# A change to a kernel

A Trainium2 kernel in raw Bass. Each change is traced through the code before it is run; then its result is given, and at the end why.

## The inputs

From the reference program:

~~~python
D_MODEL = 1024
BATCH = 1
SEQ = 512
DEPTH = 1
CHUNK = 64
D_MIX = D_MODEL
SSD_HEADS = 8
SSD_HEAD_DIM = 64
SSD_INNER = SSD_HEADS * SSD_HEAD_DIM
SSD_GROUPS = 2
SSD_STATE = 128
CONV_WIDTH = 4
SSD_CONV_DIM = SSD_INNER + 2 * SSD_GROUPS * SSD_STATE
ATT_HEADS = 8
ATT_HEAD_DIM = 64
ATT_INNER = ATT_HEADS * ATT_HEAD_DIM
Q_BLOCK = 128
N_EXPERT_GROUPS = 4
EXPERTS_PER_GROUP = 4
N_EXPERTS = N_EXPERT_GROUPS * EXPERTS_PER_GROUP
TOP_K = 2
D_FF_EXPERT = 512
DEEPNORM_ALPHA = (2.0 * DEPTH) ** 0.25
DEEPNORM_BETA = (8.0 * DEPTH) ** -0.25
LN_EPS = 1e-5
RMS_EPS = 1e-5
IN_SIZES = (SSD_INNER, SSD_CONV_DIM, SSD_HEADS, ATT_INNER, ATT_INNER, ATT_INNER, ATT_HEADS)
D_IN_PROJ = SSD_INNER + SSD_CONV_DIM + SSD_HEADS + 3 * ATT_INNER + ATT_HEADS
DEPTH_2 = 2
N_MIXERS = 2
N_ATTN_LAYERS = (DEPTH_2 + 1) // 2
N_RWKV_LAYERS = DEPTH_2 // 2
DA_HEADS = 8
DA_HEAD_DIM = D_MODEL // (2 * DA_HEADS)
DA_QBLOCK = 128
RW_HEAD = 64
RW_HEADS = D_MODEL // RW_HEAD
RW_GN_EPS = 64e-5
def setup_inputs(seed=0):
    out = dict(first_inputs(seed))
    for name, value in second_inputs(seed + 1).items():
        if name != "x":
            out[name + "_2"] = value
    return out
def setup_inputs(seed=0):
    import zlib
    import numpy as np
    out = dict(_drawn_inputs(seed))
    spreads = {}
    factors = {'conv_b': 3.993,
     'router_group_b': 5.462,
     'router_expert_b': 5.397,
     'attn_subln_g_2': 6.278,
     'rw_w1_2': 8.0,
     'rw_w2_2': 8.0,
     'rw_a0_2': 5.613,
     'rw_k_k_2': 8.0,
     'rw_k_a_2': 8.0,
     'rw_lnx_g_2': 22.646,
     'rw_lnx_b_2': 23.475,
     'moe_rg_b_2': 6.131,
     'moe_re_b_2': 6.286}
    for name, (base, spread) in spreads.items():
        noise = np.random.default_rng([zlib.crc32(name.encode()), seed]).standard_normal(out[name].shape)
        drawn = base * np.exp(spread * noise) if base else spread * noise
        out[name] = __import__('jax').numpy.asarray(drawn.astype(out[name].dtype))
    for name, factor in factors.items():
        out[name] = (out[name] * factor).astype(out[name].dtype)
    return out
~~~

## The kernel

This version passes the check below. Parts that the changes do not touch are left out, as marked.

~~~python
from contextlib import ExitStack
import numpy as np
import concourse.bass as bass
from concourse import mybir
F32 = mybir.dt.float32
I32 = mybir.dt.int32
U32 = mybir.dt.uint32
ALU = mybir.AluOpType
ACT = mybir.ActivationFunctionType
AX = mybir.AxisListType.X
P = 128
T = 512
D = 1024
NT = T // P
NK = D // P
CH = 512
# ... lines 17 to 22 left out
HD = 64
# ... lines 24 to 53 left out
def build(nc, a, out, stop=None):
    ctx = ExitStack()
    with ctx:
# ... lines 57 to 68 left out
        ps = ctx.enter_context(nc.psum_tensor("ps", [P, 8, 512], F32))
# ... lines 70 to 72 left out
        ident, mask_qk, mask_sq, before, ones, low_ts, low_st, upto_st = (const(n) for n in range(8))
# ... lines 74 to 127 left out
        for n, ws in enumerate((
# ... lines 129 to 135 left out
        def chunk_dst(src, n):
            return slot(n % SLOTS).rearrange("p (k n) -> p k n", k=src.shape[1])
# ... lines 138 to 147 left out
        def expert_src(l, e, kind):
            return (gate_src, up_src, down_src)[kind][l][bass.ds(e, 1), :, :].rearrange("e (k p) n -> p (e k) n", p=P)
        def load_expert_chunk(eng, l, e, j, n):
            src = expert_src(l, e, kinds(n - j)[j])
            eng.dma_start(chunk_dst(src, n), src).then_inc(arrived[n % SLOTS].sem, 16)
# ... lines 153 to 162 left out
        def transpose_stage(src, dst):
            t0 = tr.take(NK)
            with nc.Block() as block:
                @block.tensor
                def _(pe):
                    for k in range(NK):
                        for j in range(NT):
                            ins = pe.transpose(ps[:, k, j * P:(j + 1) * P], src(j, k), ident)
                        ins.then_inc(tr.sem, 1)
                @block.scalar
                def _(act):
                    for k in range(0, NK, 2):
                        act.wait_ge(tr.sem, t0 + k + 1)
                        act.activation(dst[:, k, :], ps[:, k, :], ACT.Copy)
                @block.vector
                def _(dve):
                    for k in range(1, NK, 2):
                        dve.wait_ge(tr.sem, t0 + k + 1)
                        dve.tensor_copy(dst[:, k, :], ps[:, k, :])
# ... lines 182 to 220 left out
        def turn_tile(pe, j, n0):
            wait_tile(pe, j, n0)
            for c in range(2):
                for k in range(4):
                    at = (4 * c + k) * P
                    ins = pe.transpose(ps[:, 2 * j + c, k * P:(k + 1) * P], x_tok[:, j, at:at + P], ident)
                ins.then_inc(tr.sem, 1)
        def take_tile(act, j, n0):
            for c in range(2):
                act.wait_ge(tr.sem, n0["tr"] + 2 * j + c + 1)
                ins = act.activation(xT[:, 4 * c:4 * c + 4, j * P:(j + 1) * P],
                                     ps[:, 2 * j + c, :].rearrange("p (k t) -> p k t", k=4), ACT.Copy)
            return ins
        def norm_bases(turned):
            return {"stat": stat.take(NT), "sq": sq.take(NT), "scaled": scaled.take(NT), "ln_done": ln_done.take(NT - 1),
                    "tr": tr.take(2 * NT if turned else 0)}
# ... lines 237 to 246 left out
        def load_router(pool, l):
            NR, wr, brow = router_at(l)
            def load(dst, src):
                pool.dma_start(dst, src).then_inc(router_in.sem, 16)
            link = Chain(pool, pool_chain)
            link(pool.memset(router_mem, 0.0))
            with nc.allow_non_contiguous_dma("router columns"):
                if l == 0:
# ... lines 255 to 257 left out
                    load(brow[:, 0:4], a["router_group_b"][0].unsqueeze(0))
                    load(brow[:, 4:NR], a["router_expert_b"][0].rearrange("g e -> (g e)").unsqueeze(0))
                else:
                    load(wr[:, :, 0:4], a["moe_rg_w_2"][l - 1].rearrange("(k p) g -> p k g", p=P))
                    load(wr[:, :, 4:NR], a["moe_re_w_2"][l - 1].rearrange("(k p) e -> p k e", p=P))
                    load(brow[:, 0:4], a["moe_rg_b_2"][l - 1].unsqueeze(0))
                    load(brow[:, 4:NR], a["moe_re_b_2"][l - 1].unsqueeze(0))
# ... lines 265 to 331 left out
        def start_stage():
            l0, z0 = x_loaded.take(16), consts.take(1)
            with nc.Block() as block:
# ... lines 335 to 340 left out
                def _(act):
                    def load(dst, src):
                        act.dma_start(dst, src).then_inc(mixer_params.sem, 16)
                    act.wait_ge(consts.sem, z0 + 1)
                    wk, b_in = w_in.rearrange("(k p) n -> p k n", p=P), a["b_in"][0]
                    with nc.allow_non_contiguous_dma("narrow columns"):
# ... lines 347 to 350 left out
                        load(brow[:, 0:T], b_in[O_Z:O_Z + T].unsqueeze(0))
                        load(brow[:, T:2 * T], b_in[O_V:O_V + T].unsqueeze(0))
                        load(bgate[0:HEADS, :], b_in[O_DT:O_DT + HEADS].unsqueeze(1))
                        load(bgate[F_ROW:F_ROW + HEADS, :], b_in[O_F:O_F + HEADS].unsqueeze(1))
# ... lines 355 to 357 left out
                def _(pool):
# ... lines 359 to 367 left out
                    for m, v in ((ident, 0.0), (mask_qk, 0.0), (mask_sq, 0.0), (before, 1.0), (ones, 1.0),
# ... lines 369 to 375 left out
                    select(ident, 1.0, ALU.not_equal, 0, -1, 1)
# ... lines 377 to 396 left out
        def in_proj_stage():
# ... lines 398 to 404 left out
            with nc.Block() as block:
# ... lines 406 to 418 left out
                def _(pe):
                    pe.wait_ge(mixer_params.sem, params)
                    pe.transpose(ps[:, 7, 0:P], param_rows, ident).then_inc(tr.sem, 1)
                    for n in range(25):
# ... lines 423 to 426 left out
                        bank = ps[:, n % 8, :]
                        if n == 0:
                            for k in range(NK):
                                ins = pe.matmul(bank[0:64, :], wsmall[:, k, :], xT[:, k, :],
# ... lines 431 to 437 left out
                        if is_tok(c):
                            pe.matmul(bank, ones[0:1, :], brow[:, (c // 5) * T:(c // 5 + 1) * T], start=True, stop=False)
                        for k in range(NK):
                            if is_tok(c):
                                ins = pe.matmul(bank, xT[:, k, j * P:(j + 1) * P], w[:, k, :],
                                                start=False, stop=(k == NK - 1))
                            else:
                                ins = pe.matmul(bank, w[:, k, j * P:(j + 1) * P], xT[:, k, :],
# ... lines 446 to 448 left out
                def _(act):
                    act.wait_ge(tr.sem, t0 + 1)
                    act.activation(param_cols, ps[:, 7, 0:56], ACT.Copy).then_inc(consts.sem, 1)
                    act.wait_ge(consts.sem, c0 + 2)
                    for n in range(25):
                        act.wait_ge(mm.sem, m0 + n + 1)
                        bank = ps[:, n % 8, :]
                        c, j = (n - 1) // 4, (n - 1) % 4
                        if n == 0:
                            ins = act.activation(gate_u, bank[0:64, :], ACT.Identity, bias=bgate, scale=sign)
                        elif c == 0:
                            ins = act.activation(z_s[:, j, :], bank, ACT.Silu)
                        elif c == 5:
                            ins = act.activation(v_tok[:, j, :], bank, ACT.Copy)
                        else:
                            dst = (xbc[:, j, 3:515], xbc[:, 4 + j, 3:515], qT[:, j, :], kT[:, j, :])[c - 1]
                            ins = act.activation(dst, bank, ACT.Identity, bias=bcol[:, 4 * (c - 1) + j:4 * (c - 1) + j + 1])
# ... lines 466 to 502 left out
        def decay_stage():
# ... lines 504 to 506 left out
            with nc.Block() as block:
                @block.gpsimd
                def _(pool):
                    with nc.allow_non_contiguous_dma("one value per partition"):
                        pool.dma_start(coef[0:HEADS, :], a["a_log"][0].unsqueeze(1)).then_inc(loaded.sem, 16)
# ... lines 512 to 515 left out
                def _(act):
# ... lines 517 to 522 left out
                    for j in range(NT):
                        act.wait_ge(tr.sem, t0 + j + 1)
                        act.activation(xs_tok[:, j, :], ps[:, j, :], ACT.Copy).then_inc(act_a.sem, 1)
                @block.vector
                def _(dve):
# ... lines 528 to 536 left out
                    dve.tensor_copy(sel, ident[:, 0:HEADS].unsqueeze(2).to_broadcast([P, HEADS, P]))
# ... lines 538 to 541 left out
                    for j in range(NT):
                        dve.wait_ge(act_a.sem, a0 + 3 + j)
                        dve.tensor_tensor(xdt[:, j, :].rearrange("p (h d) -> p h d", h=HEADS),
                                          xs_tok[:, j, :].rearrange("p (h d) -> p h d", h=HEADS),
                                          gate_u_tok[:, j, 0:HEADS].unsqueeze(2).to_broadcast([P, HEADS, HD]),
# ... lines 547 to 553 left out
                def _(pe):
                    for j in range(NT):
                        for c in range(4):
                            ins = pe.transpose(ps[:, j, c * P:(c + 1) * P], xbc_a[:, c, j * P:(j + 1) * P], ident)
                        ins.then_inc(tr.sem, 1)
                    pe.wait_ge(dve_a.sem, d0 + 1)
                    for j in range(NT):
                        pe.transpose(ps[:, 4, j * 64:(j + 1) * 64], gate_c[:, j * P:(j + 1) * P], ident[0:64, 0:64])
                        ins = pe.transpose(ps[:, 4, 256 + j * 64:256 + (j + 1) * 64], gate_u[:, j * P:(j + 1) * P],
                                           ident[0:64, 0:64])
# ... lines 564 to 570 left out
        def ssd_stage():
# ... lines 572 to 577 left out
            with nc.Block() as block:
# ... lines 579 to 582 left out
                def _(pe):
                    def decays(h):
                        for i in range(NT):
# ... lines 586 to 590 left out
                            pe.matmul(ps[:, i, 0:P], ident, mask_sq, start=True, stop=False)
# ... lines 592 to 660 left out
        def attention_stage(n_comp, q, k, v, dv_head, put, lam=None, forget=False):
            jobs = HEADS * NT
            prob = [[view(xt_mem, (2 * b + c) * T, T) for c in range(2)] for b in range(2)]
            turned = [view(xt_mem, (4 + b) * T, T) for b in range(2)]
# ... lines 665 to 677 left out
            with nc.Block() as block:
                if forget:
# ... lines 680 to 696 left out
                    def _(sp):
                        sp.wait_ge(consts.sem, z0 + 1)
                        sp.dma_start(ybuf.rearrange("(r p) d -> p r d", p=P),
                                     zeros.unsqueeze(1).to_broadcast([P, ybuf.shape[0] // P, D])).then_inc(zeroed.sem, 16)
                        sp.wait_ge(zeroed.sem, zeroed.take(16) + 16)
                @block.tensor
                def _(pe):
                    def scores(n):
# ... lines 705 to 709 left out
                        for lo, hi in ((j * P, (j + 1) * P), (0, j * P))[0:1 + (j > 0)]:
                            parts = [score(n, c)[:, lo:hi] for c in range(n_comp)]
                            if lo == j * P:
                                for part in parts:
                                    pe.matmul(part, ident, mask_qk, start=True, stop=False)
                            for c, part in enumerate(parts):
# ... lines 716 to 724 left out
                    def turn(n):
# ... lines 726 to 731 left out
                        for i in range(n % NT + 1):
                            ins = pe.transpose(ps[:, 4 + n % 2, i * P:(i + 1) * P],
                                               prob[n % 2][0][:, i * P:(i + 1) * P], ident)
                        ins.then_inc(tr.sem, 1)
                    def product(n):
# ... lines 737 to 740 left out
                        for i in range(n % NT + 1):
                            ins = pe.matmul(ps[:, 6 + n % 2, 0:dv_head], turned[n % 2][:, i * P:(i + 1) * P],
# ... lines 743 to 758 left out
                def _(act):
                    def take_faded(h):
                        act.wait_ge(pe_c.sem, f0 + h + 1)
                        act.activation(faded[h % 2], ps[:, 2 + h % 2, :], ACT.Copy).then_inc(ev.sem, 1)
                    if forget:
                        take_faded(0)
                    for s in range(jobs + 2):
# ... lines 766 to 776 left out
                        if 0 <= n:
# ... lines 778 to 780 left out
                            act.activation(turned[n % 2][:, 0:width(n)], ps[:, 4 + n % 2, 0:width(n)], ACT.Copy)\
                               .then_inc(act_b.sem, 1)
                @block.vector
                def _(dve):
                    link = Chain(dve, dve_chain)
                    if forget:
                        dve.tensor_scalar(sel, ident[:, F_ROW:F_ROW + HEADS].unsqueeze(2).to_broadcast([P, HEADS, P]),
# ... lines 788 to 817 left out
        def moe_stage(l, alpha, g_src, b_src, last):
# ... lines 819 to 849 left out
            def bc(v, n):
                return v.unsqueeze(2).to_broadcast([P, v.shape[1], n])
            def mid(v, n):
                return v.unsqueeze(1).to_broadcast([P, n, v.shape[1]])
            m0, d0, a0 = mm.take(1), dve_a.take(3), act_a.take(2)
            ready = consts.take(1)
            with nc.Block() as block:
# ... lines 857 to 878 left out
                def _(dve):
                    link = Chain(dve, dve_chain)
                    def pick_max(dst, tmp, x, m, iota, n):
# ... lines 882 to 885 left out
                        link(dve.tensor_tensor(dst, tmp, bc(first, n), ALU.is_equal))
# ... lines 887 to 892 left out
                    link(dve.tensor_tensor(es.rearrange("p j (g e) -> p j g e", g=G),
                                           el.rearrange("p j (g e) -> p j g e", g=G),
                                           pen.unsqueeze(3).to_broadcast([P, NT, G, EPG]), ALU.add))
# ... lines 896 to 921 left out
                    for n, pk in enumerate((pick1, pick2)):
# ... lines 923 to 938 left out
            def rows_at(g):
                return ybuf[bass.ds(g * BLK, BLK), :].rearrange("r (q n) -> q r n", q=4)
            with nc.Block() as block:
                @block.sync
                def _(sp):
                    def load_third(e):
                        for kind in range(3):
                            src = expert_src(l, e, kind)
                            sp.dma_start(third_at[kind].rearrange("p (k n) -> p k n", k=src.shape[1]), src)\
                              .then_inc(arrived_x[kind].sem, 16)
                    def follow(i, q):
                        sp.wait_ge(s_down, value(sp, bass.ds(3 * i + q + 1, 1)))
# ... lines 951 to 968 left out
                def _(pe):
                    def gather():
                        for j in range(NT):
                            for q, at in enumerate(quarters):
# ... lines 973 to 976 left out
                    def turn_inputs():
                        for h in range(2):
                            ins = pe.transpose(ps[:, 1, h * P:(h + 1) * P], x_rows[:, h, :], ident)
# ... lines 980 to 984 left out
                    def expert(i, q):
# ... lines 986 to 997 left out
                        start, end = value(pe, bass.ds(3 * i + q, 1), 0), value(pe, bass.ds(3 * i + q + 1, 1))
                        with pe.Fori(start, end) as g:
# ... lines 1000 to 1002 left out
                            for k in range(NK):
                                for q, at in enumerate(quarters):
# ... lines 1005 to 1010 left out
                            pe.transpose(ps[:, 3, 0:P], hidden, ident).then_inc(s_hturned, 1)
# ... lines 1012 to 1015 left out
                            for f in range(NT):
                                for q, at in enumerate(quarters):
# ... lines 1018 to 1026 left out
                def _(act):
                    def take_rows():
                        act.activation(x_rows, ps[:, 0, 0:W].rearrange("p (h c) -> p h c", h=2), ACT.Copy).then_inc(s_rows, 1)
# ... lines 1030 to 1045 left out
                    act.activation(spot, eps_ln, ACT.Copy)
# ... lines 1047 to 1080 left out
            with nc.Block() as block:
# ... lines 1082 to 1094 left out
                def _(pool):
                    for j in range(NT):
                        for n, y in enumerate((y1, y2)):
                            pool.indirect_dma_start(out=y[:, j, :], out_offset=None, in_=ybuf,
                                                    in_offset=bass.IndirectOffsetOnAxis(ap=slots_i[:, n, j:j + 1], axis=0))\
# ... lines 1100 to 1104 left out
                def _(act):
                    for j in range(NT):
                        act.activation(x_tok[:, j, :], x_tok[:, j, :], ACT.Copy, scale=alpha).then_inc(act_a.sem, 1)
# ... lines 1108 to 1138 left out
        def qkv_stage():
# ... lines 1140 to 1146 left out
            with nc.Block() as block:
# ... lines 1148 to 1173 left out
                def _(act):
                    act.wait_ge(dve_a.sem, x0 + 1)
                    act.activation(sums, sums, ACT.Exp).then_inc(act_a.sem, 1)
                    for n in range(24):
                        c, j = n // 4, n % 4
                        act.wait_ge(mm.sem, m0 + n + 1)
                        dst = (q2, k2)[c // 2][:, 4 * (c % 2) + j, :] if c < 4 else v2[:, j, (c - 4) * CH:(c - 3) * CH]
                        act.activation(dst, ps[:, n % 8, :], ACT.Copy).then_inc(ev.sem, 1)
# ... lines 1182 to 1190 left out
        def subln_stage():
# ... lines 1192 to 1195 left out
            with nc.Block() as block:
# ... lines 1197 to 1201 left out
                def _(dve):
# ... lines 1203 to 1210 left out
                    link(dve.tensor_tensor(o, o, ms.unsqueeze(2).to_broadcast([P, 32, P]), ALU.mult))
                    dve.tensor_tensor(o, o, subln.unsqueeze(1).to_broadcast([P, 32, P]), ALU.mult)
        rT = view(arena, 0, NK, T)
        k3 = view(arena, NK * T, NK, T)
# ... lines 1215 to 1222 left out
        same_head = small[:, 592:720]
        def rkv_stage():
# ... lines 1225 to 1227 left out
            buf = {"w": view(arena, 2 * NK * T, NK, T), "a": k3}
# ... lines 1229 to 1239 left out
            with nc.Block() as block:
# ... lines 1241 to 1244 left out
                def _(pool):
# ... lines 1246 to 1248 left out
                    link(pool.memset(same_head, 0.0))
                    pool.memset(same_head[0:HD, 0:HD], 1.0)
                    pool.memset(same_head[HD:P, HD:P], 1.0).then_inc(consts.sem, 1)
                @block.vector
                def _(dve):
# ... lines 1254 to 1257 left out
                    for n, name in enumerate(mixes):
# ... lines 1259 to 1265 left out
                def _(pe):
                    pe.wait_ge(mixer_params.sem, l0 + 16 * 11)
                    pe.transpose(ps[:, 7, 0:P], param_rows, ident).then_inc(tr.sem, 1)
                    order = list(mixes)
                    for n, job in enumerate(jobs):
                        if n >= 8:
                            pe.wait_ge(ev.sem, e0 + n - 7)
                        bank = ps[:, n % 8, :]
# ... lines 1274 to 1276 left out
                        if n < 4:
                            w, o = ((w1, bank[0:64, :]), (a1, bank[64:128, :]),
                                    (g1[:, :, 0:P], bank), (g1[:, :, P:GATE_LORA], bank[0:GATE_LORA - P, :]))[n]
                            for k in range(NK):
                                ins = pe.matmul(o, w[:, k, :], xm[:, k, :], start=(k == 0), stop=(k == NK - 1))
                        else:
# ... lines 1283 to 1287 left out
                            for k in range(NK):
                                if name == "v":
                                    ins = pe.matmul(bank, xm[:, k, j * P:(j + 1) * P], w[:, k, :],
                                                    start=(k == 0), stop=(k == NK - 1))
                                else:
                                    ins = pe.matmul(bank, w[:, k, j * P:(j + 1) * P], xm[:, k, :],
# ... lines 1294 to 1296 left out
                def _(act):
                    def load(dst, src):
                        act.dma_start(dst, src).then_inc(mixer_params.sem, 16)
# ... lines 1300 to 1302 left out
                    for n, src in ((K_K, a["rw_k_k_2"][0]), (K_A, a["rw_k_a_2"][0]), (W0, a["rw_w0_2"][0]),
                                   (A0, a["rw_a0_2"][0]), (R_K, r_k)):
                        load(param_rows[(6 + n) * NK:(7 + n) * NK, :], src.rearrange("(k p) -> k p", p=P))
# ... lines 1306 to 1311 left out
                    act.activation(mu, ps[:, 7, 0:6 * NK].rearrange("p (n k) -> p n k", n=6), ACT.Copy)
                    act.activation(par, ps[:, 7, 6 * NK:(6 + N_PAR) * NK].rearrange("p (n k) -> p n k", n=N_PAR), ACT.Copy)\
                       .then_inc(consts.sem, 1)
                    for n, job in enumerate(jobs):
                        act.wait_ge(mm.sem, m0 + n + 1)
                        bank = ps[:, n % 8, :]
                        if n < 4:
                            dst, src, f = ((h_wa[0:64, :], bank[0:64, :], ACT.Tanh), (h_wa[64:128, :], bank[64:128, :], ACT.Copy),
                                           (h_g, bank, ACT.Sigmoid), (h_g2, bank[0:GATE_LORA - P, :], ACT.Sigmoid))[n]
                        else:
                            name, c, j = job
                            src, f = bank, ACT.Copy
                            dst = v3[:, j, c * CH:(c + 1) * CH] if name == "v" else (rT if name == "r" else k3)[:, 4 * c + j, :]
                        act.activation(dst, src, f).then_inc(ev.sem, 1)
        def wkv_stage():
            first = mixer_at[2]
            mem = [slot((first + 2 + n) % SLOTS) for n in range(4)]
            logd, lr, cum, before_d, inv, decay, kk, norm = (view(mem[0], n * T, T) for n in range(8))
            XX = view(mem[1], 0, 8, 2 * P)
            TT = view(mem[1], 16 * P, 8, P)
            QC = view(mem[1], 24 * P, 8, P)
            Z = view(mem[2], 0, 8, P)
            MT = view(mem[2], 8 * P, NC_R, P)
            NN = view(mem[2], 16 * P, NC_R, HD)
            S = view(mem[2], 20 * P, NC_R, HD)
            Y0 = view(mem[2], 24 * P, NT, 2, HD)
            AKM = view(mem[3], 0, 8, 4 * P)
            spare = 3 * NK * T
            keep, rkr, RQ = (view(arena, spare + n * T, T) for n in range(3))
            RH = view(arena, spare + 3 * T, 8, P)
            lora2 = view(arena, spare + 5 * T, 2, P)
            BZ = [view(arena, spare + 5 * T + 2 * P + e * T, T) for e in range(2)]
            KZ = [view(xt_mem, 7 * T, T), view(mem[2], 28 * P, T)]
            tile4 = "p (j t) -> p j t"
            AR = view(xt_mem, 0, NT, 2, P)
            A_T, R_T = AR[:, :, 0, :], AR[:, :, 1, :]
            B_T, K_T = view(xt_mem, 2 * T, T), view(xt_mem, 3 * T, T)
            B_tok, K_tok, V = (view(xt_mem, n * T, NT, P) for n in (4, 5, 6))
            low_st_d = mask_sq
            masks = cst[:, 6 * P:8 * P]
# ... lines 1352 to 1357 stand in the diff
            assert RC == 2 * RB
            names = ("lora2", "heads_apart", "first_lora", "lora", "par", "sig", "sq", "shift", "first_sums", "ssq", "exp", "inverse", "first_wide", "ops", "turned", "tok", "val", "low", "lowm",
                     "q", "qc", "qc2", "z", "zc", "zc2", "q2", "q2c", "r2", "r2c", "y0", "y0c", "mn", "mnc", "yy", "yc")
            E = {n: signal(f"wkv_{n}").sem for n in names}
            p_akm, d_low, d_akm, p_sq, a_sq, p_tt, d_tt = (signal(f"wkv_{n}").sem for n in (
                "products", "low_masked", "masked", "squared", "squares_taken", "t_products", "t_added"))
            p_s, d_s = signal("wkv_state_product").sem, signal("wkv_state").sem
            chain_v = signal("wkv_dve_chain").sem
            PREPARE_LINKS, TURN_LINKS = 11, 13
            class LoopChain:
                def __init__(self, eng, sem, base, turn, n):
                    self.eng, self.sem, self.base, self.turn, self.n, self.at = eng, sem, base, turn, n, 0
                def __call__(self, ins):
                    self.at += 1
                    ins.then_inc(self.sem, 1)
                    self.eng.wait_ge(self.sem, self.turn * self.n + self.base + self.at)
            def rows_of(e):
                return slice(e * HD, (e + 1) * HD)
            def tile_of(mem3, n):
                return mem3[:, bass.ds(n, 1), :].rearrange("p o t -> p (o t)")
            def turns(eng, turn):
                with eng.Fori(0, NK - 1) as i:
                    turn(i, True)
                turn(NK - 1, False)
            with nc.Block() as block:
                @block.gpsimd
                def _(pool):
                    def take_lora2(n):
                        for e in range(2):
                            ins = pool.tensor_tensor(lora2[:, e, :], w2a2[:, bass.ds(n * P, P)],
                                                     same_head[:, e * HD:e * HD + 1].to_broadcast([P, P]), ALU.mult)
                        ins.then_inc(E["lora2"], 1)
                    def heads_apart(n):
                        pool.wait_ge(E["ops"], n + 1)
                        for src, dst in ((B_T, BZ), (K_T, KZ)):
                            for e in range(2):
                                ins = pool.tensor_tensor(dst[e], src, same_head[:, e * HD:e * HD + 1].to_broadcast([P, T]),
                                                         ALU.mult)
                        ins.then_inc(E["heads_apart"], 1)
                    def turn(i, more):
                        if more:
                            pool.wait_ge(E["lora"], i + 1)
                            take_lora2(i + 1)
                        for u in range(8):
                            pool.wait_ge(d_low, i * 8 + u + 1)
                            pool.tensor_tensor(AKM[:, u, 0:P], AKM[:, u, 0:P], XX[:, u, P:2 * P], ALU.subtract)
                            pool.tensor_tensor(TT[:, u, :], XX[:, u, P:2 * P], ident, ALU.add).then_inc(d_akm, 1)
                        pool.wait_ge(E["yc"], i + 1)
                        pool.tensor_copy(V, v3[:, :, bass.ds(i * P, P)]).then_inc(E["val"], 1)
                        if more:
                            heads_apart(i + 1)
                    link = Chain(pool, pool_chain)
                    link(pool.memset(keep, 1.0))
                    link(pool.memset(keep.rearrange("p (c t) -> p c t", c=NC_R)[:, :, 0:1], 0.0))
                    link(pool.memset(MT, 0.0))
                    link(pool.tensor_copy(low_st_d, low_st))
                    for r in range(P // RB - 1):
                        link(pool.memset(low_st_d[r * RB:(r + 1) * RB, (r + 1) * RB:P], 0.0))
                    pool.tensor_copy(cols[:, 32:33], one_col).then_inc(consts.sem, 1)
                    take_lora2(0)
                    heads_apart(0)
                    turns(pool, turn)
                @block.tensor
                def _(pe):
                    def lora(u):
                        return pe.matmul(ps[:, u, strip], lora2[:, u // NT, :], h_wa[:, u % NT * P:(u % NT + 1) * P],
                                         start=True, stop=True)
                    def head_sums():
                        for j in range(NT):
                            ins = pe.matmul(ps[:, 0, 3 * P + 2 * j:3 * P + 2 * j + 2], norm[:, j * P:(j + 1) * P],
                                            same_head[:, 0:P:HD], start=True, stop=True)
# ... lines 1429 to 1443 stand in the diff
                                            BZ[e][:, j * P:(j + 1) * P], start=True, stop=True)
                        ins.then_inc(E["low"], 1)
                        for u, (e, j) in enumerate(units):
                            if u == 0:
                                pe.wait_ge(E["tok"], i + 1)
                            if u == 4:
                                pe.wait_ge(E["lowm"], i + 1)
                            if u == 6:
                                pe.wait_ge(E["yc"], i + 1)
                            for n, src in enumerate((BZ, KZ)):
                                ins = pe.matmul(ps[:, u, 2 * n * P:2 * (n + 1) * P], src[e][:, j * P:(j + 1) * P],
                                                AR[:, j, :, :], start=True, stop=True)
                            ins.then_inc(p_akm, 1)
                        for r in range(ROUNDS):
                            for u in range(8):
                                if r == 0:
                                    pe.wait_ge(d_akm, i * 8 + u + 1)
                                else:
                                    pe.wait_ge(a_sq, i * 8 * ROUNDS + 8 * (r - 1) + u + 1)
                                    pe.wait_ge(d_tt, i * 8 * ROUNDS + 8 * (r - 1) + u + 1)
                                x, xt = XX[:, u, 0:P], XX[:, u, P:2 * P]
                                pe.matmul(ps[:, u, 0:P], xt, x, start=True, stop=True)
                                pe.matmul(ps[:, u, P:2 * P], x, xt, start=True, stop=True).then_inc(p_sq, 1)
                            if more and r == 0:
                                pe.wait_ge(E["lora2"], i + 2)
                            if more and r == 1:
                                pe.wait_ge(E["sq"], i + 2)
                            if more and r == 2:
                                pe.wait_ge(E["inverse"], i + 2)
                            if r == 3:
                                pe.wait_ge(E["val"], i + 1)
                            for u in range(8):
                                pe.wait_ge(a_sq, i * 8 * ROUNDS + 8 * r + u + 1)
                                ins = pe.matmul(ps[:, u, 2 * P:3 * P], XX[:, u, 0:P], TT[:, u, :], start=True, stop=True)
                                if more and r == 0:
                                    ins = lora(u)
                                if more and r == 1 and u == 0:
                                    ins = head_sums()
                                if more and r == 2 and u < NT:
# ... lines 1483 to 1488 left out
                        def four(half, bank, lhs, rhs, done):
                            for u in range(4 * half, 4 * half + 4):
                                ins = pe.matmul(ps[:, bank + half, u % 4 * P:(u % 4 + 1) * P], lhs(u), rhs[:, u, :],
# ... lines 1492 to 1498 left out
                        for half in range(2):
                            four(half, 1, lambda u: TT[:, u, :], RH, E["q"])
                        for half in range(2):
                            pe.wait_ge(E[("qc", "qc2")[half]], i + 1)
                            four(half, 5, lambda u: AKM[:, u, 0:P], QC, E["z"])
                        for half in range(2):
                            pe.wait_ge(E[("zc", "zc2")[half]], i + 1)
                            four(half, 1, lambda u: TT[:, u, :], Z, E["q2"])
                        pe.wait_ge(E["q2c"], 2 * i + 1)
                        for u in range(4):
                            r2(u)
                        pe.wait_ge(E["q2c"], 2 * i + 2)
                        r2(4)
                        for half in range(2):
                            hs = rows_of(half)
                            m = [ps[rows_of(e), 5 + half, j * HD:(j + 1) * HD] for e, j in units]
                            n = [ps[rows_of(e), 7 * (1 - half), j * HD:(j + 1) * HD] for e, j in units]
                            in_turn = [(u, *units[u]) for j in range(NT) for u in (j, NT + j)]
                            for u, e, j in in_turn:
                                pe.matmul(m[u], QC[hs, u, 0:HD], B_tok[hs, j, rows_of(e)], start=True, stop=True)
                            for u, e, j in in_turn:
                                pe.matmul(n[u], B_tok[hs, j, rows_of(e)], QC[hs, u, HD:P], start=True, stop=False)
                                ins = pe.matmul(n[u], K_tok[hs, j, rows_of(e)], V[hs, j, rows_of(e)], start=False, stop=True)
                            ins.then_inc(E["mn"], 1)
                        pe.wait_ge(E["mnc"], i + 1)
                        for c in range(1, NC_R + 1):
                            if 2 <= c < NC_R:
                                pe.wait_ge(d_s, i * (NC_R - 1) + c - 1)
                            if c < NC_R:
                                pe.matmul(ps[:, 1, c * HD:(c + 1) * HD], MT[:, c - 1, :], S[:, c - 1, :],
                                          start=True, stop=True).then_inc(p_s, 1)
                            if c <= 3:
# ... lines 1531 to 1536 stand in the diff
                            ins = pe.matmul(o, AKM[:, c - 1, 3 * P:4 * P], V[:, j, rows_of(e)], start=False, stop=True)
                        ins.then_inc(E["y0"], 1)
# ... lines 1539 to 1544 stand in the diff
                        ins.then_inc(E["yy"], 1)
                    pe.wait_ge(E["lora2"], 1)
                    for u in range(8):
                        ins = lora(u)
                    ins.then_inc(E["first_lora"], 1)
                    pe.wait_ge(E["sq"], 1)
                    pe.wait_ge(E["lora"], 1)
                    head_sums().then_inc(E["first_sums"], 1)
                    pe.wait_ge(E["inverse"], 1)
# ... lines 1554 to 1559 stand in the diff
                    def sigmoids(n):
                        act.wait_ge(E["lora"], n + 1)
                        act.wait_ge(E["par"], n + 1)
                        act.activation(logd, logd, ACT.Sigmoid, bias=pcol[:, W0:W0 + 1])
                        act.activation(lr, lr, ACT.Sigmoid, bias=pcol[:, A0:A0 + 1]).then_inc(E["sig"], 1)
                    def exponentials(n):
                        act.wait_ge(E["shift"], n + 1)
                        act.activation(decay, cum, ACT.Exp)
                        act.activation(inv, cum, ACT.Exp, scale=-1.0)
# ... lines 1569 to 1581 stand in the diff
                            for u in range(8):
                                act.wait_ge(p_sq, i * 8 * ROUNDS + 8 * r + u + 1)
                                act.activation(XX[:, u, :], ps[:, u, 0:2 * P], ACT.Copy).then_inc(a_sq, 1)
                            if more and r == 0:
                                sigmoids(i + 1)
                            if more and r == 1:
                                exponentials(i + 1)
                        for bank, dst, done, taken in ((1, QC, "q", "qc"), (5, Z, "z", "zc")):
# ... lines 1590 to 1599 stand in the diff
                    c0 = consts.total + 1
                    def take_lora(u):
                        return dve.tensor_copy((logd, lr)[u // NT][:, u % NT * P:(u % NT + 1) * P], ps[:, u, strip])
                    def take_sums():
                        return dve.tensor_copy(heads, ps[:, 0, 3 * P:3 * P + 2 * NT].rearrange("p (j e) -> p j e", j=NT))
                    def unit_kk(j):
                        kj = kk[:, j * P:(j + 1) * P]
                        return dve.tensor_tensor(kj, kj, ps[:, j, strip], ALU.mult)
                    def squares(n, link):
                        dve.tensor_copy(pcol, par[:, :, bass.ds(n, 1)].rearrange("p n o -> p (n o)")).then_inc(E["par"], 1)
                        dve.wait_ge(E["par"], n + 1)
                        link(dve.tensor_scalar(kk, tile_of(k3, n), pcol[:, K_K:K_K + 1], None, ALU.mult))
                        dve.tensor_tensor(norm, kk, kk, ALU.mult).then_inc(E["sq"], 1)
                    def log_decays(n, link):
                        dve.wait_ge(E["sig"], n + 1)
                        link(dve.tensor_scalar(logd, logd, -float(np.exp(-0.5)), None, ALU.mult))
                        link(dve.tensor_tensor_scan(cum, keep, logd, 0.0, ALU.mult, ALU.add))
                        dve.tensor_tensor(before_d, cum, logd, ALU.subtract).then_inc(E["shift"], 1)
                        link(dve.tensor_scalar(K_T, lr, 1.0, pcol[:, K_A:K_A + 1], ALU.subtract, ALU.mult))
                        link(dve.scalar_tensor_tensor(K_T, K_T, 1.0, tile_of(k3, n), ALU.add, ALU.mult))
                    def inverse_norms(n, link):
                        dve.wait_ge(E["exp"], n + 1)
                        link(dve.tensor_scalar(heads, heads, 1e-12, None, ALU.max))
                        link(dve.reciprocal(heads, heads))
                        dve.tensor_copy(norm.rearrange("p (j e c) -> p j e c", j=NT, e=2),
                                        heads.unsqueeze(3).to_broadcast([P, NT, 2, HD])).then_inc(E["inverse"], 1)
                    def operands(n, link):
                        dve.scalar_tensor_tensor(A_T, kk.rearrange(tile4, j=NT), -1.0, before_d.rearrange(tile4, j=NT), ALU.mult, ALU.mult)
                        link(dve.tensor_tensor(B_T, kk, lr, ALU.mult))
                        dve.tensor_tensor(B_T, B_T, inv, ALU.mult)
                        dve.tensor_tensor(R_T, tile_of(rT, n).rearrange(tile4, j=NT), decay.rearrange(tile4, j=NT), ALU.mult)
                        link(dve.scalar_tensor_tensor(rkr, tile_of(rT, n), pcol[:, R_K:R_K + 1], K_T, ALU.mult, ALU.mult))
                        link(dve.tensor_tensor(K_T, K_T, inv, ALU.mult))
                        dve.memset(spot, 0.0).then_inc(E["ops"], 1)
                    def turn(i, more):
# ... lines 1635 to 1637 left out
                        dve.tensor_tensor(XX[:, :, 0:P], ps[:, 4:6, :].rearrange("p b (u c) -> p (b u) c", u=4),
                                          low_ts.unsqueeze(1).to_broadcast([P, 8, P]), ALU.mult).then_inc(E["lowm"], 1)
                        for u in range(8):
                            dve.wait_ge(p_akm, i * 8 + u + 1)
                            dve.tensor_tensor(XX[:, u, P:2 * P], ps[:, u, 0:P], low_st_d, ALU.mult)
                            dve.tensor_tensor(AKM[:, u, :].rearrange("p (a c) -> p a c", a=2),
                                              ps[:, u, :].rearrange("p (a c) -> p a c", a=2),
                                              masks.unsqueeze(1).to_broadcast([P, 2, 2 * P]), ALU.mult).then_inc(d_low, 1)
                        if more:
                            squares(i + 1, link)
                        for r in range(ROUNDS):
                            for u in range(8):
                                dve.wait_ge(p_tt, i * 8 * ROUNDS + 8 * r + u + 1)
                                ins = dve.tensor_tensor(TT[:, u, :], TT[:, u, :], ps[:, u, 2 * P:3 * P], ALU.add)
                                if more and r == 0:
                                    ins = take_lora(u)
                                if more and r == 1 and u == 0:
                                    ins = take_sums()
                                if more and r == 2 and u < NT:
                                    ins = unit_kk(u)
                                if r == 3:
                                    ins = dve.tensor_copy(RH[:, u, HD:P], ps[:, u, 3 * P:3 * P + HD])
                                ins.then_inc(d_tt, 1)
                            if more and r == 0:
                                dve.memset(spot, 0.0).then_inc(E["lora"], 1)
                            if more and r == 1:
                                dve.memset(spot, 0.0).then_inc(E["ssq"], 1)
                            if more and r == 0:
                                log_decays(i + 1, link)
                            if more and r == 1:
                                inverse_norms(i + 1, link)
                            if more and r == 2:
                                link(dve.memset(spot, 0.0))
                                dve.wait_ge(E["tok"], i + 1)
                                operands(i + 1, link)
                        for bank, dst, done, taken in ((2, QC, "q", "qc2"), (6, Z, "z", "zc2")):
                            dve.wait_ge(E[done], 2 * i + 2)
                            dve.tensor_copy(dst[:, 4:8, :], ps[:, bank, :].rearrange("p (u c) -> p u c", u=4)).then_inc(E[taken], 1)
# ... lines 1676 to 1683 left out
                        for half in range(2):
                            dve.wait_ge(E["mn"], 2 * i + 1 + half)
                            for e in range(2):
                                dve.tensor_tensor(mt[rows_of(e), :, half, e * HD:(e + 1) * HD],
                                                  ps[rows_of(e), 5 + half, 0:NT * HD].rearrange("p (j i) -> p j i", j=NT),
                                                  ident[rows_of(e), rows_of(e)].unsqueeze(1).to_broadcast([HD, NT, HD]), ALU.add)
                            ins = dve.tensor_tensor(nn[:, :, half, :], ps[:, 7 * (1 - half), 0:NT * HD].rearrange("p (j i) -> p j i", j=NT),
                                                    pe2[:, :, half].unsqueeze(2).to_broadcast([P, NT, HD]), ALU.mult)
# ... lines 1692 to 1728 left out
        def wkv_out_stage():
# ... lines 1730 to 1738 left out
            def by_channel(row):
                return row.rearrange("p (c v) -> p c v", c=NK).unsqueeze(2).to_broadcast([P, NK, NT, P])
            with nc.Block() as block:
# ... lines 1742 to 1745 left out
                def _(pool):
                    for dst, src in ((g2a, a["rw_g2_2"][0][0:P]), (g2b[0:GATE_LORA - P, :], a["rw_g2_2"][0][P:GATE_LORA]),
                                     (ln_g, a["rw_lnx_g_2"][0].partition_broadcast(P)),
                                     (ln_b, a["rw_lnx_b_2"][0].partition_broadcast(P))):
                        pool.dma_start(dst, src).then_inc(loaded.sem, 16)
# ... lines 1751 to 1763 left out
                def _(dve):
                    link = Chain(dve, dve_chain)
                    wide = [P, 64, HD]
                    link(dve.tensor_copy(bonus_all.rearrange("p c j e -> p c (j e)"), k3[:, :, 0:2 * NT]))
                    link(dve.tensor_reduce(mean, y, AX, ALU.add))
                    link(dve.tensor_scalar(mean, mean, 1.0 / HD, None, ALU.mult))
                    link(dve.tensor_tensor(y, y, mean.unsqueeze(2).to_broadcast(wide), ALU.subtract))
# ... lines 1771 to 1773 left out
                    for c in range(NK):
                        ins = dve.tensor_tensor(tmp_c[:, c, :, :].rearrange("p j (e v) -> p j e v", e=2),
                                                v3[:, :, c * P:(c + 1) * P].rearrange("p j (e v) -> p j e v", e=2),
                                                bonus_all[:, c, :, :].unsqueeze(3).to_broadcast([P, NT, 2, HD]), ALU.mult)
# ... lines 1778 to 1780 left out
                    link(dve.tensor_tensor(y, y, var.unsqueeze(2).to_broadcast(wide), ALU.mult))
# ... lines 1782 to 1861 left out
~~~

## The check

Each version is built for the chip and then run in the instruction-level simulator with its race detector on. The run must end, and the outputs must be finite and agree with the reference within bounds. A version can fail by a data race, a semaphore race, a deadlock, NaN or inf, wrong values, a read of memory that it has not written, or a refusal by the build. The simulator fills memory that was never written with NaN and refuses most reads of bytes that still belong to an earlier tile. The race detector takes semaphore waits and drains, with what follows from them, as order. Queue order serves between TensorE's matmuls and transposes, except in the row-tile case below; on another engine it does not order a compute instruction's write after an earlier compute instruction's read, whatever the distance. It also counts as data races, when nothing orders them, two engines on one PSUM bank and 32-partition quadrant, reads included; two matmuls from different row tiles of one tiling mode into one bank and quadrant; and two Pool instructions in which different Q7 cores both read or both write the same 16 partitions, the cores being counted from each operand's start partition. A wait on an engine's compute instruction covers its earlier compute instructions. Most reads of SBUF or PSUM bytes last written under another tensor's name are refused, padding included.

## Change 1, to the kernel above

~~~diff
--- before.py
+++ after.py
@@ -1352,6 +1352,7 @@
             pcol = cols[:, 16:16 + N_PAR]
             p_end = cols[:, 24:24 + NC_R]
             heads = view(cols, 33, NT, 2)
+            TURNED = (0, 2, 6, 7)
             strip = slice(3 * P, 4 * P)
             units = [(e, j) for e in range(2) for j in range(NT)]
             ROUNDS = RB.bit_length() - 2
@@ -1429,15 +1430,17 @@
                         return ins
                     def wide(j):
                         return pe.transpose(ps[:, j, strip], norm[:, j * P:(j + 1) * P], ident)
+                    def turn_operand(n):
+                        for j in range(NT):
+                            if n < 3:
+                                src = (A_T, B_T.rearrange(tile4, j=NT), K_T.rearrange(tile4, j=NT))[n]
+                                pe.transpose(ps[:, TURNED[n], j * P:(j + 1) * P], src[:, j, :], ident)
+                            else:
+                                ins = pe.matmul(ps[:, TURNED[n], 2 * j:2 * j + 2], rkr[:, j * P:(j + 1) * P],
+                                                same_head[:, 0:P:HD], start=True, stop=True)
+                        if n == 3:
+                            ins.then_inc(E["turned"], 1)
                     def turn(i, more):
-                        pe.wait_ge(E["ops"], i + 1)
-                        for n, src in enumerate((A_T, B_T.rearrange(tile4, j=NT), K_T.rearrange(tile4, j=NT))):
-                            for j in range(NT):
-                                pe.transpose(ps[:, n, j * P:(j + 1) * P], src[:, j, :], ident)
-                        for j in range(NT):
-                            ins = pe.matmul(ps[:, 3, 2 * j:2 * j + 2], rkr[:, j * P:(j + 1) * P], same_head[:, 0:P:HD],
-                                            start=True, stop=True)
-                        ins.then_inc(E["turned"], 1)
                         pe.wait_ge(E["heads_apart"], i + 1)
                         for u, (e, j) in enumerate(units):
                             ins = pe.matmul(ps[:, 4 + e, j * P:(j + 1) * P], A_T[:, j, :],
@@ -1531,6 +1534,10 @@
                                 ins = r2(c + 4)
                             if c == 3:
                                 ins.then_inc(E["r2"], 1)
+                            if more and c == 2:
+                                pe.wait_ge(E["ops"], i + 2)
+                            if more and 2 <= c <= 5:
+                                turn_operand(c - 2)
                             e, j = units[c - 1]
                             o = ps[:, 4, (2 * j + e) * HD:(2 * j + e + 1) * HD]
                             pe.matmul(o, AKM[:, c - 1, P:2 * P], QC[:, c - 1, HD:P], start=True, stop=False)
@@ -1539,6 +1546,8 @@
                         pe.wait_ge(E["r2c"], i + 1)
                         pe.wait_ge(E["y0c"], i + 1)
                         pe.wait_ge(d_s, (i + 1) * (NC_R - 1))
+                        if more:
+                            pe.wait_ge(E["tok"], i + 2)
                         for e, j in units:
                             ins = pe.matmul(ps[:, 6 + e, j * P:(j + 1) * P], RQ[rows_of(e), j * P:(j + 1) * P],
                                             S[rows_of(e), 2 * j:2 * j + 2, :], start=True, stop=True)
@@ -1554,6 +1563,9 @@
                     for j in range(NT):
                         ins = wide(j)
                     ins.then_inc(E["first_wide"], 1)
+                    pe.wait_ge(E["ops"], 1)
+                    for n in range(4):
+                        turn_operand(n)
                     turns(pe, turn)
                 @block.scalar
                 def _(act):
@@ -1569,13 +1581,15 @@
                         act.activation(before_d, before_d, ACT.Exp)
                         act.wait_ge(E["ssq"], n + 1)
                         act.activation(heads, heads, ACT.Sqrt).then_inc(E["exp"], 1)
+                    def take_operands(n):
+                        act.wait_ge(E["turned"], n + 1)
+                        act.activation(RH.rearrange("p (e j) c -> p j e c", e=2)[:, :, :, 0:HD],
+                                       ps[:, TURNED[0], :].rearrange("p (j e c) -> p j e c", j=NT, e=2), ACT.Copy)
+                        for bank, dst in zip(TURNED[1:3], (B_tok, K_tok)):
+                            act.activation(dst, ps[:, bank, :].rearrange(tile4, j=NT), ACT.Copy)
+                        act.activation(k3[:, bass.ds(n, 1), 0:2 * NT], ps[:, TURNED[3], 0:2 * NT].unsqueeze(1), ACT.Copy)\
+                           .then_inc(E["tok"], 1)
                     def turn(i, more):
-                        act.wait_ge(E["turned"], i + 1)
-                        act.activation(RH.rearrange("p (e j) c -> p j e c", e=2)[:, :, :, 0:HD],
-                                       ps[:, 0, :].rearrange("p (j e c) -> p j e c", j=NT, e=2), ACT.Copy)
-                        for n, dst in enumerate((B_tok, K_tok)):
-                            act.activation(dst, ps[:, 1 + n, :].rearrange(tile4, j=NT), ACT.Copy)
-                        act.activation(k3[:, bass.ds(i, 1), 0:2 * NT], ps[:, 3, 0:2 * NT].unsqueeze(1), ACT.Copy).then_inc(E["tok"], 1)
                         act.wait_ge(E["yc"], i + 1)
                         act.activation(RQ.rearrange(tile4, j=NT), R_T, ACT.Copy)
                         for r in range(ROUNDS):
@@ -1590,10 +1604,13 @@
                             act.wait_ge(E[done], 2 * i + 1)
                             act.activation(dst[:, 0:4, :], ps[:, bank, :].rearrange("p (u c) -> p u c", u=4), ACT.Copy)\
                                .then_inc(E[taken], 1)
+                        if more:
+                            take_operands(i + 1)
                         act.wait_ge(E["y0"], i + 1)
                         act.activation(Y0, ps[:, 4, :].rearrange("p (j e c) -> p j e c", j=NT, e=2), ACT.Copy).then_inc(E["y0c"], 1)
                     sigmoids(0)
                     exponentials(0)
+                    take_operands(0)
                     turns(act, turn)
                 @block.vector
                 def _(dve):
~~~

### Trace

1. The hunks in order.
- Constants: `TURNED = (0, 2, 6, 7)` replaces PSUM banks 0 to 3 for the turned A, B, K and the bonus sums.
- PE `turn_operand(n)`: three transpose sets and the `rkr` matmuls, with `turned` on the last. The block at the head of `turn`, with its `ops` wait, goes.
- PE c loop: `ops` wait at c=2, `turn_operand(c - 2)` for c=2..5.
- PE before the yy matmuls: wait `tok` >= i+2.
- PE prologue: wait `ops` >= 1, then four `turn_operand` calls.
- ACT: `take_operands(n)` holds the four copies into `RH`, `B_tok`, `K_tok`, `k3[:, n, 0:8]` and increments `tok`. It replaces the head of `turn`.
- ACT: called after the z copy with i+1, and once with 0 before `turns`.

2. Counts. NK=8, so `more` holds for i=0..6. Prologue: `ops`=1, `turned`=1, ACT waits 1, `tok`=1. Turn 0: DVE `operands(1)` in round 2 gives `ops`=2, PE waits 2, `turned`=2, `take_operands(1)` waits 2, `tok`=2, PE waits 2. Turn 3: all reach 5. Turn 6: all reach 8. Turn 7 adds none, and its waits `tok` >= 8 are met. Eight increments serve eight channel tiles. Each of these semaphores has one incrementing engine in the printed lines, so no wait can be met by a rival increment.

3. Can the engines form a cycle? DVE needs `tok` >= i+1 before `operands(i+1)`; that comes from turn i-1 or the prologue. PE at c=2 needs `ops` >= i+2, which DVE gives in round 2, ahead of its round 3 work that PE has already consumed. ACT waits `turned` after the z copy; PE reaches c=5 needing only `d_s`, `ops`, `mnc` and earlier items. ACT's whole turn is printed apart from untouched lines, and nothing PE needs between z and c=5 comes from ACT. `y0` comes after c=8, and ACT is free for it once `tok` is given. No cycle.

4. Bank by bank, is each TURNED bank free at its write?
Bank 0 (c=2): last written by `n` of half 1, `7 * (1 - half)` = 0, and read by DVE into `nn`. PE waits `mnc`, and at c=2 also `d_s` >= 7i+1. The exact `mnc` increment is left out, but its i+1 count is one per turn, and PE's state products need both halves of `MT`.
Bank 2 (c=3): holds q2 of units 4 to 7; PE waits `q2c` >= 2i+2 before `r2(4)`.
Bank 6 (c=4): `m` of half 1, closed like bank 0; the z data there was taken at `zc2`.
Bank 7 (c=5): `n` of half 0, likewise. Turn i-1's yy results in 6 and 7 were released by `yc` >= i+1, awaited at u == 6.

5. Does something else use those banks during c=2..8? State products use bank 1, `o` uses bank 4. The bank of `r2` is left out. Could it be bank 2? `r2(0)` to `r2(3)` are issued after only `q2c` >= 2i+1, while bank 2's q2 may still be under a DVE read, so those are not there. Banks 5, 6, 7 and 0 receive m and n while r2 results are outstanding, bank 4 receives full-width y0, and bank 1 the states. Bank 3 fits what is printed for all; the bank of `r2(4)` to `r2(7)` stays unprinted.

6. Are the readers of TURNED banks finished before the next write? yy writes banks 6 and 7 after `pe.wait_ge(E["tok"], i + 2)`, which covers all four ACT copies. The next turn first writes banks 4 and 5: bank 4's Y0 read is closed by `y0c`, bank 5's by the wait that closed m. Then u == 0 waits `tok` >= (i+1)+1 before bank 0. Bank 3 is closed by `r2c`, bank 1 by `d_s` >= 7(i+1).

7. Row tiles. The m and n matmuls contract over 64 rows, as do the yy ones; the transposes use 128. Between half 1's row tile in bank 6 and the transpose stands DVE's read and a PE wait; between the transpose and yy stands ACT's read and the `tok` wait. PE queue order is not relied on there.

8. SBUF destinations, now written a turn earlier. `RH[..., 0:HD]` of tile i+1 overwrites tile i's: its printed reader is `four(half, 1, ..., RH, E["q"])`, long before c=5. `B_tok` and `K_tok` of tile i are read by the m and n matmuls, before the c loop. ACT waits `turned` >= i+2, and a wait on a PE instruction covers earlier ones. The o matmuls at c=6..8 read `AKM`, `QC` and `V` only; yy reads `RQ` and `S`. `RH[:, u, HD:P]` is a disjoint part written by DVE in round 3.

9. Is `k3[:, i+1, 0:8]` overwritten too soon? `tile_of(k3, i+1)` is read in `squares` and `log_decays`, rounds before `ops`. The chain `ops` → PE → `turned` → ACT orders the write after them. `k3` for i+2 is another tile.

10. Sources. `A_T`, `B_T`, `K_T`, `rkr` for i+1 are complete at `ops` >= i+2: the increment sits on the last DVE instruction of `operands`. Their next overwrite begins at `log_decays(i+2)` with `K_T` in round 0 of turn i+1. DVE gets there after `p_tt`, from PE instructions issued after the transposes. Pool's read of `K_T` in `heads_apart(i+1)` is covered through PE's `heads_apart` >= i+2 wait.

11. Did the removed head carry orders? The low matmuls lost the direct `ops` wait; Pool's `heads_apart` follows `ops` >= i+1, so `A_T` stays ordered. ACT's `RQ` copy of `R_T` lost `turned`, which followed `ops`; it now comes after `take_operands(i)` on the same engine, which waited `turned`, itself after `ops`. `R_T` is rewritten in round 2 after `a_sq` → `p_tt`, so that copy is finished.

12. Prologue. wide(j) writes strips in banks 0 to 3, which DVE consumes in `unit_kk`; the prologue DVE calls are left out, but `operands(0)` needs the normalised `kk` and `ops` >= 1 follows. Lora strips in banks 6 and 7 were taken before `E["lora"]`. Nothing else holds these banks.

13. Pairing and legality. n=1 goes to bank 2 and `B_tok`, n=2 to bank 6 and `K_tok`: `zip(TURNED[1:3], ...)` gives 2 and 6. n=0 is 0, n=3 is 7 on both sides. Outputs are fp32, at most 512 columns, one bank each, as the Trainium skill's PSUM page requires. The same page says a starting matmul clears bits over its bank: the o group is in bank 4, and `turn_operand` is issued before `start=True` anyway. In bank 7 four starting matmuls write disjoint column pairs, with no later accumulation. Reads cover just columns 0:8.

14. Weighing. No fault was met. The riskiest new accesses are the `turn_operand` writes into banks 6 and 7 between m/n and yy; `mnc` with `d_s` closes one side and `pe.wait_ge(E["tok"], i + 2)` the other. The remaining doubt is the unprinted bank of the later `r2` units. The forecast is a pass.

Verdict before the run: it passes the check (chance of passing: 90 in 100).

### Result

The version passed the check.

## Why change 1 passed

A near version failed with a data race:

~~~text
PsumBankConflict: PSUM bank conflict (core 0): Activation READ(ps) and the earlier PE WRITE(ps) both use PSUM bank 5, partitions 0-31, and nothing orders them: the earlier instruction is PE instruction #8244 and engine Activation is only synchronized with PE instructions through #8236.
Prior Instruction I-7539 :  PE Matmult out=[dt.float32@ps_set+2944:[[4096, 128], [1, 128]]] in=[dt.float32@arena_set+16000:[[16448, 128], [1, 128]], dt.float32@xt_mem_set+768:[[4096, 128], [1, 128]]] start_tensor_calc=True stop_tensor_calc=True tile_size=(128, 128) tile_position=(0, 0)  update:S[wkv_low]++1
[cut]
~~~

From that version to this one:

~~~diff
--- before.py
+++ after.py
@@ -1353,5 +1353,5 @@
             p_end = cols[:, 24:24 + NC_R]
             heads = view(cols, 33, NT, 2)
-            TURNED = (0, 2, 5, 7)
+            TURNED = (0, 2, 6, 7)
             strip = slice(3 * P, 4 * P)
             units = [(e, j) for e in range(2) for j in range(NT)]
~~~

The weakest place is the entry to turn 0. `turn_operand(n)` runs in the prologue, then the removed block leaves the low matmuls waiting only on `E["heads_apart"]`. They write `ps[:, 4 + e, ...]`, banks 4 and 5, while ACT may still be in `take_operands(0)`. `TURNED = (0, 2, 6, 7)` keeps all four turned banks clear of them. The next PE writes to banks 0, 2, 6 and 7 are the products, and `pe.wait_ge(E["tok"], i + 1)` at `u == 0` precedes those.

The near version had 5 in place of 6, so ACT's copy into `K_tok` read bank 5. The named PE write carries `wkv_low`. Its offset 2944 is 5 * 512 + 384, so e=1, j=3, the last of eight low matmuls. ACT was synchronized through #8236, eight before #8244. That fits #8236 as the prologue's last `rkr` matmul, the one that increments `turned`. The pair is therefore likely `take_operands(0)` against turn 0. In later turns `pe.wait_ge(E["tok"], i + 2)` stands before the yy matmuls and so before the next low ones.

The deciding rule is in the message and the check: two engines on one PSUM bank and quadrant need an order. The Trainium skill's PSUM page calls the same overlap a hardware collision.

The trace in hindsight. The forecast was right. Step 6 comes nearest to the deciding point: it says the next turn first writes banks 4 and 5 and that the `u == 0` wait on `tok` precedes bank 0. It follows only a turn that comes after yy, and step 12 stops before the low matmuls of turn 0. So the prologue entry, where no yy wait stands between the transposes and low, was not tested, and step 14 names a different riskiest place. Steps 4 and 5 rest on left-out lines for the `mnc` increment and the bank of `r2`, as does step 6 where it says bank 3 is closed by `r2c`; step 12 does so for the DVE prologue. The pass settles in the simulator that no conflict arises there.

To carry over. When a PSUM hand-off moves from the head of a loop turn to the end of the previous one, with a prologue copy, check the first turn separately: each bank and quadrant still being read must be absent from every write issued before the first wait from which the end of that read follows.
